# A change to a kernel

A Trainium2 kernel in raw Bass. Each change is traced through the code before it is run; then its result is given, and at the end why.

## The inputs

From the reference program:

~~~python
D_MODEL = 1024
BATCH = 1
SEQ = 512
DEPTH = 2
HEAD_DIM = 64
RET_HEADS = 8
DIL_HEADS = 8
SB_HEADS = D_MODEL // HEAD_DIM
RET_WIDTH = RET_HEADS * HEAD_DIM
DIL_WIDTH = DIL_HEADS * HEAD_DIM
SB_WIDTH = SB_HEADS * HEAD_DIM
HYB_IN = 4 * RET_WIDTH + 3 * DIL_WIDTH
D_FF = 2816
BLOCK = 128
RET_CHUNK = 128
RET_ROPE_THETA = 10000.0
ROPE_THETA = 500000.0
ROPE_DIM = HEAD_DIM // 4
DILATED_PATTERNS = ((128, 1), (512, 4), (2048, 16))
NORM_EPS = 1e-6
GN_EPS = 1e-5
N_EVEN = (DEPTH + 1) // 2
N_ODD = DEPTH // 2
MIX_WIDTH = D_MODEL
POOL_WIDTH = D_MODEL // 2
POOL_WINDOWS = (2, 4, 8, 16)
POOL_GROUPS = len(POOL_WINDOWS)
POOL_GC = POOL_WIDTH // POOL_GROUPS
NSA_HEADS = (MIX_WIDTH - POOL_WIDTH) // HEAD_DIM
KV_GROUPS = 2
HEADS_PER_GROUP = NSA_HEADS // KV_GROUPS
N_BRANCH = 3
CMP_LEN = 32
CMP_STRIDE = 16
SEL_LEN = 64
SEL_TOPN = 16
WINDOW = 512
Q_BLOCK = 128
D_FF_2 = 4 * D_MODEL
ROPE_THETA_2 = 10000.0
EPS = 1e-6
NEG = -1e30
FORCED_SCORE = 1e4
def setup_inputs(seed=0):
    out = dict(first_inputs(seed))
    for name, value in second_inputs(seed + 1).items():
        if name != "x":
            out[name + "_2"] = value
    return out
def setup_inputs(seed=0):
    import zlib
    import numpy as np
    out = dict(_drawn_inputs(seed))
    spreads = {}
    factors = {'ffn1_norm': 3.903,
     'ffn2_norm': 5.185,
     'ret_gn': 6.666,
     'final_norm': 2.67,
     'b_mod_2': 2.736,
     'norm1_2': 6.794,
     'q_norm_2': 8.0,
     'k_norm_2': 8.0}
    for name, (base, spread) in spreads.items():
        noise = np.random.default_rng([zlib.crc32(name.encode()), seed]).standard_normal(out[name].shape)
        drawn = base * np.exp(spread * noise) if base else spread * noise
        out[name] = __import__('jax').numpy.asarray(drawn.astype(out[name].dtype))
    for name, factor in factors.items():
        out[name] = (out[name] * factor).astype(out[name].dtype)
    return out
~~~

## The kernel

This version passes the check below. Parts that the changes do not touch are left out, as marked.

~~~python
from contextlib import ExitStack
import numpy as np
import concourse.bass as bass
from concourse import mybir
P = 128
SEQ = 512
D = 1024
KC = D // P
TB = SEQ // P
HD = 64
DEPTH = 2
D_FF = 2816
# ... lines 13 to 47 left out
class Cursor:
    def __init__(self):
# ... lines 50 to 84 left out
        self.oq = 0
# ... lines 86 to 113 left out
def hybrid_stack_kernel(nc, A, out, stop=None):
# ... lines 115 to 188 left out
    with ExitStack() as ctx:
# ... lines 190 to 251 left out
        ps = ctx.enter_context(nc.psum_tensor("ps", [P, 8, SEQ], F32))
# ... lines 253 to 260 left out
        for name in [
# ... lines 262 to 270 left out
            "cb_sub", "cb_exp", "cb_t", "cb_pt", "cb_mix", "cb_o", "cb_w", "cb_y", "nh_mm", "nh_t", "nh_v", "oq_hi", "oq_lo", "oq_mm", "oq_x", "om_hi", "om_lo", "om_mm", "om_x", "y6_hi", "y6_lo", "mod_silu", "mod_mul", "mod_add", "mod_red",
# ... lines 272 to 327 left out
        def proj_piece_T(pe, e, bank, piece, inc, soon=None, soon_at=2):
# ... lines 329 to 338 left out
        def keep_warm(pe, bank, n=1):
# ... lines 340 to 503 left out
                                           start=(k == 0 and m == 0), stop=(k == KC - 1 and m == 2))
                    if t == 0 and c.mid:
                        c.mid()
                        c.mid = None
                    elif t == 1 and c.soon:
                        c.soon()
                        c.soon = None
                    elif t == 2 and c.third:
                        c.third()
                        c.third = None
                mm.then_inc(s["slab_used"], 1)
            lo = 0
            if q0 < 2:
                for j in range(2 - q0):
                    step(j, j)
                lo = 2 - q0
            elif (c.soon or begins_early) and n > 1:
                step(0, 0)
                lo = 1
            if begins_early:
                pe.wait_ge(s["x_ready"], KC * c.outs)
            first_then_pairs(pe, lo, n, step)
            c.slab += n
            c.proj += n
        def dense_T(pe, c, n):
            for _ in range(n):
                pe.wait_ge(s["w_lo_done"], c.slab + 1)
                pe.wait_ge(s["evac_act"], c.proj - 1)
                pe.wait_ge(s["evac_dve"], c.proj - 1)
                bank = 4 + 2 * (c.proj % 2)
                wbuf, hbuf = (w_hi, w_lo), (h_hi, h_lo)
                for piece in range(2):
                    for k in range(KC):
                        at = k * 256 + piece * P
                        for m, (a, b) in enumerate(THREE):
                            mm = pe.matmul(ps[:, bank + piece], wbuf[a][:, c.slab % 2, at:at + P], hbuf[b][:, k],
                                           start=(k == 0 and m == 0), stop=(k == KC - 1 and m == 2))
                            if piece == 1 and k == KC - 1 and m == 2:
                                mm.then_inc(s["slab_used"], 1)
                                c.slab += 1
                                c.proj += 1
                            yield
        def pe_next_half(pe, c):
            wbuf, hbuf = (w_hi, w_lo), (h_hi, h_lo)
            for j, kind in enumerate("TTVVTT"):
                pe.wait_ge(s["w_lo_done"], c.slab + 1)
                e = c.slab % 2
                for part in range(2):
                    p = 2 * j + part
                    bank = 6 + p % 2
                    if 2 <= p < 6:
                        pe.wait_ge(s["nh_t"], p - 1)
                    elif 6 <= p < 10:
                        pe.wait_ge(s["nh_v"], p - 5)
                    elif p >= 10:
                        pe.wait_ge(s["nh_t"], p - 5)
                    ticks = 0
                    for t in (0,) if kind == "T" else (2 * part, 2 * part + 1):
                        for k in range(KC):
                            for m, (a, b) in enumerate(THREE):
                                first, final = k == 0 and m == 0, k == KC - 1 and m == 2
                                if kind == "T":
                                    at = k * 256 + part * P
                                    mm = pe.matmul(ps[:, bank], wbuf[a][:, e, at:at + P], hbuf[b][:, k], start=first, stop=final)
                                else:
                                    mm = pe.matmul(ps[:, bank, (t % 2) * 256:(t % 2) * 256 + 256],
                                                   hbuf[b][:, k, t * P:(t + 1) * P], wbuf[a][:, e, k * 256:k * 256 + 256],
                                                   start=first, stop=final)
                                ticks += 2 if kind == "T" else 1
                                if ticks == 48:
                                    mm.then_inc(s["slab_used" if part else "nh_mm"], 1)
                                    c.slab += part
                                if ticks % 2 == 0:
                                    yield
        def advance(fill, n):
            for _ in range(n):
                next(fill, None)
        def pe_out_half(pe, c, banks=(2, 3)):
            nb = len(banks)
            wbuf, hbuf = (w_hi, w_lo), (h_hi, h_lo)
# ... lines 584 to 595 stand in the diff
                        if k == 3 and m == 2:
                            mm.then_inc(s["slab_used" if d % 4 == 3 else "oq_mm"], 1)
                            c.slab += d % 4 == 3
                            c.oq += 1
                        yield
        def om_bank(d):
            return {4: 2, 5: 3, 7: 2}.get(d, 7)
        def pe_out_more(pe, c):
            pe.wait_ge(s["w_lo_done"], c.slab + 1)
            pe.wait_ge(s["om_lo"], 2)
            pe.wait_ge(s["oq_x"], c.oq)
            wbuf = (w_hi, w_lo)
            for d in range(KC):
                if d in (4, 5):
                    pe.wait_ge(s["sb_exp"], 2 * c.sb + 28)
                elif d:
                    pe.wait_ge(s["om_x"], d if d < 6 else d - 2)
                for k in range(2):
                    at = k * D + d * P
                    for m, (a, b) in enumerate(THREE):
                        mm = pe.matmul(ps[:, om_bank(d)], wbuf[a][:, c.slab % 2, at:at + P], om_part(k, b),
                                       start=(k == 0 and m == 0), stop=(k == 1 and m == 2))
                        if k == 1 and m == 2:
                            mm.then_inc(s["slab_used" if d == KC - 1 else "om_mm"], 1)
                            c.slab += d == KC - 1
                        yield
        def pe_dil_values(pe, c):
            pe.wait_ge(s["w_lo_done"], c.slab + 1)
            wbuf, hbuf = (w_hi, w_lo), (h_hi, h_lo)
            for n, (ks, pair) in enumerate(((range(4, KC), 0), (range(4, KC), 1), (range(4), 0), (range(4), 1))):
                for k in ks:
                    for t in (2 * pair, 2 * pair + 1):
                        for m, (a, b) in enumerate(THREE):
                            mm = pe.matmul(ps[:, 2 + pair, (t % 2) * 256:(t % 2) * 256 + 256],
                                           hbuf[b][:, k, t * P:(t + 1) * P],
                                           wbuf[a][:, c.slab % 2, k * 256:k * 256 + 256],
                                           start=(k == 4 and t % 2 == 0 and m == 0), stop=(k == 3 and m == 2),
                                           skip_group_check=True)
                            if k == ks[-1] and t % 2 == 1 and m == 2 and n in (1, 2):
                                mm.then_inc(s["dv_half"], 1)
                            elif k == ks[-1] and t % 2 == 1 and m == 2 and n == 3:
                                mm.then_inc(s["slab_used"], 1)
                                c.slab += 1
                                c.proj += 1
                            yield
        POOL_UNITS = (0, 1, 3, 4)
        def half_unit(spec, d):
            lo, per = spec["fill"]
            return lo + (12 * d + 11) // per
        def pe_outp_ahead(pe, c):
            pe.wait_ge(s["w_lo_done"], c.slab + 1)
            pe.wait_ge(s["a_lo_done"], c.outp + 1)
            pe.wait_ge(s["oq_x"], c.oq - 1)
            wbuf, abuf = (w_hi, w_lo), (a_hi, a_lo)
            for m, (a, b) in enumerate(THREE):
                pe.matmul(ps[:, 2], wbuf[a][:, c.slab % 2, 2 * P:3 * P], abuf[b][:, c.outp % 2, 0:SEQ],
                          start=(m == 0), stop=False)
        def pe_outp_stick(pe, c, products):
            pe.wait_ge(s["w_lo_done"], c.slab + 1)
            pe.wait_ge(s["y6_lo"], 1)
            pe.wait_ge(s["x_ready"], KC * c.outs)
            pe.wait_ge(s["sb_exp"], 2 * c.sb - 2)
            pe.wait_ge(s["om_x"], KC)
            for d in (2, 3, 4, 5, 7):
                products(0, 0, d, True, False)
            pe.wait_ge(s["sb_exp"], 2 * c.sb)
            pe.wait_ge(s["sb_y"], 8)
            for d in (0, 1, 6):
                products(0, 0, d, True, False)
            pe.wait_ge(s["a_lo_done"], c.outp + 1)
            c.order = update_order(c)
            for d in c.order:
                mm = products(0, 1, d, False, True)
                mm.then_inc(s["slab_used" if d == c.order[-1] else "bank_done"], 1)
            c.slab += 1
            c.outp += 1
            c.outs += 1
        def pe_outp(pe, c, n, after="act"):
            s0, r0 = c.slab, c.outp
            wbuf, abuf = (w_hi, w_lo), (a_hi, a_lo)
# ... lines 676 to 691 left out
            if after == "att":
                last_banks = (4, 5)
                pe.wait_ge(s["att_max"], 2 * c.att)
                pe.wait_ge(s["oq_x"], c.oq)
# ... lines 696 to 978 left out
        def act_attention(eng, c, spec, hook, begun=False):
# ... lines 980 to 1008 left out
            c.oq += KC
# ... lines 1010 to 1022 left out
        def dve_attention(eng, c, spec, hook, gain, begun=False):
            n = 4 * len(spec["pairs"])
            n_mm = c.oq // 4 * 3
# ... lines 1026 to 1074 left out
            c.oq += KC
# ... lines 1076 to 1411 left out
        def _(pe):
# ... lines 1413 to 1416 left out
            for ph in phases:
# ... lines 1418 to 1512 left out
                    pe_attention(pe, c, dil_spec, beside, True)
                elif ph[0] == "stick":
                    half = ph[1]
                    u0 = 16 * half
                    q_at, k_at, v_of, _ = sb_homes(half)
                    if half == 0:
                        pe.wait_ge(s["evac_act"], c.proj - 2)
                        pe.wait_ge(s["evac_dve"], c.proj - 2)
                        next_half = pe_next_half(pe, c)
                        ahead = 1
                    else:
                        out_half, out_more = pe_out_half(pe, c, (7,)), pe_out_more(pe, c)
                        ahead = 2
                    def sb_z(v):
                        u = u0 + v
                        pair, J = sb_unit(v)
                        if half == 0 and v >= 2:
                            pe.wait_ge(s["sb_exp"], 2 * (u - 1))
                        elif half and v < 2:
                            pe.wait_ge(s["sb_exp"], 2 * (u - 1))
                        elif half and v == 2:
                            pe.wait_ge(s["sb_y"], 4)
                        elif half:
                            pe.wait_ge(s["sb_exp"], 2 * (u - 2))
                        if half and v % 4 == 0:
                            pe.wait_ge(s["nh_t"], (6, 6, 7, 8)[pair])
                        for o in range(2):
                            pe.matmul(sb_bank(u, o)[:, 0:SEQ - J * P], act[qk_rows(o), k_at + pair, J * P:(J + 1) * P],
                                      act[qk_rows(o), q_at + pair, J * P:], start=True, stop=True).then_inc(s["sb_z"], 1)
                    def sb_a(v):
                        u = u0 + v
                        J = sb_unit(v)[1]
                        W = SEQ - J * P
                        if J == 3:
                            pe.wait_ge(s["sb_msk"], 2 * (u + 1))
                        else:
                            pe.wait_ge(s["sb_low"], sb_splits(u))
                        if J < 2:
                            pe.wait_ge(s["sb_sum"], 4 * (u // 4) + 4 - 2 * J)
                        for o in range(2):
                            if J == 3:
                                mm = pe.matmul(sb_bank(u, o)[:, 0:W], C("neg_tri"), sb_sp(u, o), start=False, stop=True,
                                               skip_group_check=True)
                            else:
                                pe.matmul(sb_bank(u, o)[:, 0:W], tri_r[:, :], sb_hi[o][:, 0:W], start=False, stop=False,
                                          skip_group_check=True)
                                pe.matmul(sb_bank(u, o)[:, 0:W], tri_r[:, :], sb_lo(u, o), start=False, stop=False,
                                          skip_group_check=True)
                                mm = pe.matmul(sb_bank(u, o)[:, P:W], C("neg_one"),
                                               sb_sp(u - 1, o) if J == 2 else sb_tail(J, o),
                                               start=False, stop=True, skip_group_check=True)
                            mm.then_inc(s["sb_a"], 1)
                    def sb_o(v):
                        u = u0 + v
                        pair, J = sb_unit(u)
                        pe.wait_ge(s["sb_cut"], 2 * (u + 1))
                        if J == 3 and half == 0 and pair >= 2:
                            pe.wait_ge(s["sb_y"], pair - 1)
                        elif J == 3 and half:
                            pe.wait_ge(s["nh_t"], 7)
                            pe.wait_ge(s["sb_y"], pair)
                        for o in range(2):
                            h = 2 * (pair % 4) + o
                            mm = pe.matmul(ps[qk_rows(o), sb_obank(pair), J * P:], v_of[:, J, h * HD:(h + 1) * HD],
                                           sb_w(u, o, SEQ - J * P), start=(J == 3), stop=(J == 0), skip_group_check=True)
                        mm.then_inc(s["sb_o"], 1)
                    for v in range(ahead):
                        sb_z(v)
                    for v in range(17):
                        if half and v == 0:
                            advance(next_half, 24)
                        if v + ahead < 16:
                            sb_z(v + ahead)
                        if v < 16:
                            if half == 0:
                                if v == 0:
                                    wait_projections(pe, c)
                                advance(next_half, 39 if v == 0 else 7)
                            elif v in (1, 2):
                                advance(next_half, 12 - 3 * v)
                            elif v >= 12:
                                advance(out_more, 6)
                            elif v >= 4:
                                advance(out_half, 6)
                            sb_a(v)
                            if half == 0:
                                advance(next_half, 6)
                            elif v == 0:
                                advance(next_half, 9)
                            elif v >= 12:
                                advance(out_more, 6)
                            elif v >= 4:
                                advance(out_half, 6)
                        if v:
                            sb_o(v - 1)
                    c.sb += 16
                elif ph[0] == "nsa":
                    l = ph[1]
                    pe.wait_ge(s["kd_copy"], 2 * (l + 1))
                    pe.wait_ge(s["rope_done"], c.rope)
                    pe.wait_ge(s["v_bd"], 8 * (l + 1))
                    for I in range(TB):
                        for h in range(8):
                            straight = h % 2 == h // 4
                            at = I * P + (h // 2) * 32
                            mm = pe.matmul(ps[:, h % 2, at:at + N_CMP], act[qk_rows(h), 12 + h // 2, I * P:(I + 1) * P],
                                           k_cmp[qk_rows(h), 0 if straight else 1, 0:N_CMP], start=True, stop=True)
                    mm.then_inc(s["cb_s"], 1)
                    pe_proj(pe, c, 1, "V")
                    pe.wait_ge(s["cb_w"], l + 1)
                    for g in mix_order(c):
                        for I in range(TB):
                            tr = pe.transpose(ps[:, 2 + g, I * P:(I + 1) * P],
                                              p_cmp[:, I, 4 * g:4 * g + 4].rearrange("p h n -> p (h n)"), C("ident"))
                        tr.then_inc(s["cb_t"], 1)
                    nsa_spec["layer"] = l
                    pe_scores(pe, c, nsa_spec, 0)
                    for n, g in enumerate(mix_order(c)):
                        if n:
                            wait_projections(pe, c)
                        pe.wait_ge(s["cb_pt"], 2 * l + n + 1)
                        for j in range(2):
                            pe.matmul(ps[:, 4 + 2 * g + j], v_cmp[:, g, j * P:(j + 1) * P], scr[:, 4 + g],
                                      start=True, stop=True).then_inc(s["cb_mix"], 1)
                    def mixed():
                        pe.wait_ge(s["cb_o"], 2 * (l + 1))
                        pe.wait_ge(s["cb_y"], 2 * (l + 1))
                    def pool(i):
                        if i not in POOL_UNITS:
                            return
                        g = POOL_UNITS.index(i)
                        pe.wait_ge(s["pl_x"], 4 * l + g + 1)
                        if g == 0:
                            pe.wait_ge(s["pool_loaded"], 16 * (l + 1))
                        if g >= 2:
                            pe.wait_ge(s["oq_lo"], 8 + 4 * l + g - 1)
                        pe.matmul(ps[:, 2 + g % 2], pool_w[:, g], act[:, 8 + g], start=True, stop=True
                                  ).then_inc(s["pl_mm"], 1)
                    pe_attention(pe, c, nsa_spec, pool, True, mixed)
                elif ph[0] == "nsa_pre":
                    l, step = ph[1:]
                    h0, d0 = 2 + 4 * l, 4 + 7 * l
                    def k_turn():
                        pe.wait_ge(s["hn_done"], d0 + 7)
                        pe_rope(pe, c, [(k_compressed, ps[:, 2, 0:N_CMP])], "rot")
                    def q_late():
                        pe.wait_ge(s["hn_chain"], h0 + 3)
                        pe.wait_ge(s["v_bd"], 8 * (l + 1))
                        for i in range(2):
                            pe_hn_bcast(pe, c, act[:, 14 + i], ps[:, i], hn_r, i)
                        pe_hn_sum(pe, c, [k_cmp[:, 1, 0:N_CMP]], 16)
                    if step == 1:
                        pe.wait_ge(s["x_factor"], 1)
                        pe_hn_sum(pe, c, [nbuf[:, 0]], 0, False)
                        pe.wait_ge(s["cm_w"], 64 * (l + 1))
                        pe.wait_ge(s["cm_kp"], 2 * (l + 1))
                        w1 = scr[:, 4:12].rearrange("p a t -> p (a t)").rearrange("p (b l o) -> p b l o", b=2, l=CMP_LEN)
                        fill = dense_T(pe, c, 1)
                        c.begun = 1
                        for kv in range(2):
                            for j in range(CMP_LEN):
                                if j % 8 == 0:
                                    advance(fill, 6)
                                if (kv, j) == (0, 0):
                                    pe_hn_sum(pe, c, [nbuf[:, 1]], 8)
                                if (kv, j) == (0, 16):
# ... lines 1679 to 1716 left out
        def _(eng):
# ... lines 1718 to 1724 left out
            for pi, ph in enumerate(phases):
# ... lines 1726 to 1882 left out
                elif ph[0] == "stick":
# ... lines 1884 to 1966 left out
                    if half:
                        c.oq += KC
# ... lines 1969 to 2188 left out
        def _(eng):
# ... lines 2190 to 2204 left out
            for pi, ph in enumerate(phases):
# ... lines 2206 to 2435 left out
                elif ph[0] == "dilated":
# ... lines 2437 to 2440 left out
                    def hook(i):
# ... lines 2442 to 2447 left out
                        elif i in (6, 7):
                            for g in (2 * i - 12, 2 * i - 11):
                                eng.wait_ge(s["oq_hi"], g + 1)
                                eng.wait_ge(s["ret_y"], g + 1)
                                eng.tensor_tensor(h_lo[:, 4 + g], act[:, g], h_hi[:, 4 + g].bitcast(F32), ALU.subtract
                                                  ).then_inc(s["oq_lo"], 1)
# ... lines 2454 to 2464 left out
                elif ph[0] == "stick":
# ... lines 2466 to 2514 left out
                    def next_half_T(p):
# ... lines 2516 to 2520 left out
                        eng.scalar_tensor_tensor(act[:, at], ps[:, 6 + p % 2], HD ** -0.5 if p < 4 else 1.0, rstd[:, :],
                                                 ALU.mult, ALU.mult).then_inc(s["nh_t"], 1)
                    def out_part(d):
                        if d % 4 == 3:
                            eng.wait_ge(s["slab_used"], s0 + d // 4 + 1)
                        else:
                            eng.wait_ge(s["oq_mm"], c.oq // 4 * 3 + d // 4 * 3 + d % 4 + 1)
# ... lines 2528 to 2539 left out
                    for v in range(17):
# ... lines 2541 to 2564 left out
                        elif v < 16:
# ... lines 2566 to 2568 left out
                            if v in (2, 3):
                                for g in (2 * v - 4, 2 * v - 3):
                                    eng.wait_ge(s["oq_hi"], 4 * (c.oq // KC) + g + 1)
                                    eng.wait_ge(s["sb_y"], 4)
                                    eng.tensor_tensor(h_lo[:, 4 + g], act[:, g], h_hi[:, 4 + g].bitcast(F32), ALU.subtract
                                                      ).then_inc(s["oq_lo"], 1)
# ... lines 2575 to 2588 left out
                    if half:
                        c.oq += KC
                    c.slab += 3 if half else 6
                    c.sb += 16
                elif ph[0] == "nsa":
# ... lines 2594 to 2632 left out
                    def hook(i):
# ... lines 2634 to 2642 left out
                        if i - 3 in POOL_UNITS:
                            g = POOL_UNITS.index(i - 3)
                            eng.wait_ge(s["oq_hi"], 8 + 4 * l + g + 1)
                            eng.scalar_tensor_tensor(h_lo[:, 4 + g], ps[:, 2 + g % 2], PR("pool_scale", 4 * l + g),
                                                     h_hi[:, 4 + g].bitcast(F32), ALU.mult, ALU.subtract
                                                     ).then_inc(s["oq_lo"], 1)
# ... lines 2649 to 2821 left out
~~~

## The check

Each version is built for the chip and then run in the instruction-level simulator with its race detector on. The run must end, and the outputs must be finite and agree with the reference within bounds. A version can fail by a data race, a semaphore race, a deadlock, NaN or inf, wrong values, a read of memory that it has not written, or a refusal by the build. The simulator fills memory that was never written with NaN and refuses most reads of bytes that still belong to an earlier tile.

## Change 1, to the kernel above

~~~diff
--- before.py
+++ after.py
@@ -584,12 +584,12 @@
             for d in range(KC):
                 if d % 4 == 0:
                     pe.wait_ge(s["w_lo_done"], c.slab + 1)
-                if d == 0:
-                    pe.wait_ge(s["oq_lo"], 4 * (c.oq // KC + 1))
                 if d >= nb:
                     pe.wait_ge(s["oq_x"], c.oq - nb + 1)
                 for k in range(4):
                     at = k * SEQ + (d % 4) * P
+                    if d == 0:
+                        pe.wait_ge(s["oq_lo"], 4 * (c.oq // KC) + k + 1)
                     for m, (a, b) in enumerate(THREE):
                         mm = pe.matmul(ps[:, banks[d % nb]], wbuf[a][:, c.slab % 2, at:at + P], hbuf[b][:, 4 + k],
                                        start=(k == 0 and m == 0), stop=(k == 3 and m == 2))
~~~

### Trace

1. The single hunk is in `pe_out_half`.
   - It removes the d == 0 wait `pe.wait_ge(s["oq_lo"], 4 * (c.oq // KC + 1))`.
   - It adds, inside the k loop and for d == 0 only, `pe.wait_ge(s["oq_lo"], 4 * (c.oq // KC) + k + 1)`.
   - Touched: semaphore oq_lo, operands `h_hi[:, 4 + k]` and `h_lo[:, 4 + k]`, and the first write of bank `banks[0]` (2 by default, 7 in stick).

2. Values. KC is 8. In the dilated phase the DVE waits `oq_hi` at g + 1, so c.oq is 0 there. The old wait was 4; the new ones are 1, 2, 3, 4. In stick c.oq is 8, so the old wait was 8 and the new ones are 5 to 8. For nsa the DVE counts 8 + 4l + g + 1; with l = 0 and c.oq = 16 the new waits are 9 to 12. The last one equals the old one in every phase.

3. Does c.oq move between the four waits? `c.oq += 1` runs at k == 3, m == 2, after the k = 3 wait has been built. All four use the same base, and d = 1..7 have no such wait. Since the function is a generator, could another part raise PE's c.oq between yields? The printed PE code changes it only here. The base holds.

4. Does count 4n + k + 1 prove part k? The increments come from DVE instructions with g rising: g = 0,1 at i = 6 and 2,3 at i = 7 (dilated), g = 0,1 at v = 2 and 2,3 at v = 3 (stick), and g = 0..3 at i = 3,4,6,7 (nsa). The Trainium skill's PSUM page gives VectorE a strict FIFO queue, and each increment sits on its producing instruction. Value 4n + k + 1 therefore means h_lo parts 0..k are written.

5. h_hi is read too, with no PE wait on oq_hi. Each DVE subtraction first waits `oq_hi` at base + g + 1 and reads `h_hi[:, 4 + g]`, so oq_lo carries that order through to PE. For d >= 1 the k = 3 wait has already passed on the same queue. The operands are closed.

6. Semaphore race: waits for intermediate values of a counter incremented by one engine in order. `pool` already waits 8 + 4l + g - 1, which is an intermediate value of the same counter. Nothing clears it.

7. Deadlock: every new wait is no larger than the old one and the last is equal. If PE halts between k waits, do the producers need the unfinished group? Subtractions 0..3 need oq_hi, ret_y, sb_y or the pool product, all of which were needed before the old wait as well. No new cycle appears.

8. The old wait also delayed the first write to `banks[0]`. In nsa, pool products g = 0, 2 use bank 2 and g = 1, 3 use bank 3. The DVE reads g = 2 from bank 2 before the increment to 11, yet k = 0 with start=True now waits only for 9. `pool` has already waited for 9 and 10, so the k = 0 and k = 1 waits bring nothing. Is g = 2 read by then? Its DVE hook is i = 6. The group's start comes from `spec["fill"]`, which is left out. Eight groups of 12 matmuls at 12 per unit would end at unit 15 when lo is 8, two units past hook 6, but the attention waits that would order this are in left-out lines. Bank 3 is first written by d = 1, after the full wait. Bank 2 remains the open risk.

9. Stick uses bank 7. Its earlier user is next_half p = 11, read by `next_half_T` with the eighth nh_t. PE's ticks are 24 + 9 + 9 + 6 = 48 in half 1, so p = 11 ends at v = 2. out_half begins at v = 4, after `sb_a(3)`, which waits sb_low and sb_sum for that unit. The place of `next_half_T(11)` on the DVE is left out; reading it by v = 3 is natural, not proven.

10. Dilated uses bank 2 after pe_dil_values. The values must be evacuated before attention uses them, and this group is filled after bank 2 is evacuated. The exact lines are left out.

11. PSUM accumulation: a wait between k steps alters no flags. start stays on the first matmul of the group, so has_written bits behave as before.

12. Forecast: operands, counts and progress close on the FIFO order of the oq_lo increments. The riskiest access is the d = 0, k = 0 write into bank 2 while pool product g = 2 may still be read; no printed line shows it unordered, and the fill start appears to lie beyond hook 6. A pass is more likely, with a data race as the alternative.

Verdict before the run: it passes the check (chance of passing: 70 in 100).

### Result

The version failed with a data race.

~~~text
PsumBankConflict: PSUM bank conflict (core 0): PE WRITE(ps) and the earlier DVE READ(ps) both use PSUM bank 7, partitions 0-31, and nothing orders them: the earlier instruction is DVE instruction #927 and engine PE is only synchronized with DVE instructions through #925.
Prior Instruction I-17285 : DVE TensorScalarPtr wait:S[slab_used]>=129 out=[dt.float32@act_56_set+5632:[[11264, 128], [1, 512]]] in=[dt.float32@ps_set+3584:[[4096, 128], [1, 512]], 1, dt.float32@rstd_62_set:[[512, 128], [1, 512]]] op0=AluOpType.mult reverse0=False op1=AluOpType.mult reverse1=False apply_transpose=False is_tensor_scalar_addr=False is_scalar_tensor_tensor=True is_tensor_tensor_scan=False negate_second_output=False  update:S[nh_t]++1
Current Instruction I-5227 :  PE Matmult wait:S[oq_lo]>=5 out=[dt.float32@ps_set+3584:[[4096, 128], [1, 512]]] in=[dt.float32r@h_hi_53_set+2048:[[4096, 128], [1, 512]], dt.float32r@w_hi_51_set+2048:[[4096, 128], [1, 128]]] start_tensor_calc=True stop_tensor_calc=False tile_size=(128, 128) tile_position=(0, 0) 
~~~

## Trying a fix

Step 9 holds the fault: PE's bank 7 write waits only oq_lo>=5, while DVE #927, the nh_t read of ps+3584, lies beyond #925. The repair needs nh_t 8 before d = 0. Step 8's bank 2 risk in nsa gets a floor: part 2's oq_lo count.

~~~diff
--- before.py
+++ after.py
@@ -585,4 +585,8 @@
                 if d % 4 == 0:
                     pe.wait_ge(s["w_lo_done"], c.slab + 1)
+                if d == 0 and banks[0] == 7:
+                    pe.wait_ge(s["nh_t"], 8)
+                elif d == 0 and c.oq >= 2 * KC:
+                    pe.wait_ge(s["oq_lo"], 4 * (c.oq // KC) + 3)
                 if d >= nb:
                     pe.wait_ge(s["oq_x"], c.oq - nb + 1)
~~~

The eighth nh_t marks the last next_half_T read, so bank 7 is free before k = 0. The old wait for oq_lo 8 evidently covered that read, so waiting for it likely adds no cycle. In nsa the floor of 11 at l = 0 covers the g = 2 read and stays below the old 12. The remaining risk is a bank 2 reader in left-out attention lines that only the fourth count ordered. Chance of passing: 88 in 100.

The patched version passed the check.

The patched version passed, which bears out the bank 7 fault; it was not run on a chip. The `nh_t` wait cures it and keeps all four staged waits in stick, though the message puts the read behind the increment to 5 in the DVE's queue, so that the k = 0 wait asks for nothing more. The nsa branch adds more order than was shown to be needed: no run tested it alone, and its need rests on left-out attention lines. With l = 0 it holds k = 0 to 2 at 11, so only k = 3 keeps its own later count.

## Why change 1 failed

Two engines on one bank and quadrant must be ordered, by the check's message and the Trainium skill's PSUM page. Before the change the wait for `oq_lo` 8, met by the g = 3 subtraction at v = 3, did this through the DVE's queue order. The k = 3 wait still asks for 8, but only after the bank has been overwritten. On a chip nothing would order the two either. An overlap raises `PSUM_COLLISION` and corrupts reads, and an earlier write destroys values not yet read. How often that happens is not run.

The trace in hindsight. Step 9 reached the exact pair and then let it go: "reading it by v = 3 is natural, not proven". A likely time was taken for an order, and no semaphore was named. Its mention of `sb_a(3)` with `sb_low` and `sb_sum` was never tied to the p = 11 read.

The printed PE lines before v = 4 ask `nh_t` for less than 8: `sb_o` waits for 7, and `(6, 6, 7, 8)[pair]` reaches 8 only for pair 3, whose `sb_z(12)` is issued at v = 10. The tick count 24 + 9 + 9 + 6 = 48 is right, but it places only PE's writes.

Step 8 rightly saw that the old wait also guarded a bank, but step 12 ranked nsa's bank 2 above bank 7. The patched version adds a wait there too, and no run showed a fault at that place. Steps 2, 3, 5, 6 and 11 hold.

To carry over. When a wait before a PSUM write is weakened to a lower count, find the last accesses, reads or writes, that other engines make to the same bank and quadrants, and name what still orders each of them; covering the operands is not enough.
